# A change to a kernel

A Trainium2 kernel in raw Bass for eight cores. Each change is traced through the code before it is run; then its result is given, and at the end why.

## The inputs

From the reference program:

~~~python
D_MODEL = 1024
BATCH = 8
SEQ = 2048
DEPTH = 1
DEC_BATCH = 128
DEC_SEQ = 8
S5_WIDTH = D_MODEL // 2
S5_GROUP = 16
S5_GROUPS = S5_WIDTH // S5_GROUP
S5_STATE = 64
GM_WIDTH = D_MODEL // 2
GM_HEADS = 8
GM_HEAD_DIM = GM_WIDTH // GM_HEADS
CHUNK = 128
D_FF = ((8 * D_MODEL // 3 + 127) // 128) * 128
CONV_W = 3
IN_COLS = S5_WIDTH + 2 * GM_WIDTH + 2 * D_MODEL
EPS = 1e-6
def setup_inputs(seed: int = 0) -> dict:
    key = jax.random.key(seed)
    ks = jax.random.split(key, 40)
    f32 = jnp.float32
    def nrm(k, shape, scale):
        return jax.random.normal(k, shape, f32) * scale
    n_idx = jnp.arange(S5_STATE, dtype=f32)
    return {
        'x_prompt': nrm(ks[0], (BATCH, SEQ, D_MODEL), 1.0),
        'x_sample': nrm(ks[1], (DEC_BATCH, DEC_SEQ, D_MODEL), 1.0),
        'c_prompt': nrm(ks[2], (BATCH, D_MODEL), 1.0),
        'c_sample': nrm(ks[3], (DEC_BATCH, D_MODEL), 1.0),
        'state_ssm_re': nrm(ks[4], (DEPTH, DEC_BATCH, S5_GROUPS, S5_STATE), 0.5),
        'state_ssm_im': nrm(ks[5], (DEPTH, DEC_BATCH, S5_GROUPS, S5_STATE), 0.5),
        'state_ffn_conv': nrm(ks[6], (DEPTH, DEC_BATCH, CONV_W - 1, 2 * D_FF), 1.0),
        'norm1_g': 1.0 + nrm(ks[7], (DEPTH, D_MODEL), 0.02),
        'norm2_g': 1.0 + nrm(ks[8], (DEPTH, D_MODEL), 0.02),
        'w_ada': nrm(ks[9], (DEPTH, D_MODEL, 6 * D_MODEL), 0.3 * D_MODEL ** -0.5),
        'b_ada': nrm(ks[10], (DEPTH, 6 * D_MODEL), 0.02),
        'w_in': nrm(ks[11], (DEPTH, D_MODEL, IN_COLS), D_MODEL ** -0.5),
        's5_a_re': -0.5 + nrm(ks[12], (DEPTH, S5_GROUPS, S5_STATE), 0.01),
        's5_a_im': jnp.pi * n_idx + nrm(ks[13], (DEPTH, S5_GROUPS, S5_STATE), 0.01),
        's5_log_dt': jax.random.uniform(ks[14], (DEPTH, S5_GROUPS), f32, math.log(1e-3), math.log(1e-1)),
        's5_b_re': nrm(ks[15], (DEPTH, S5_GROUPS, S5_STATE, S5_GROUP), (2.0 * S5_GROUP) ** -0.5),
        's5_b_im': nrm(ks[16], (DEPTH, S5_GROUPS, S5_STATE, S5_GROUP), (2.0 * S5_GROUP) ** -0.5),
        's5_c_re': nrm(ks[17], (DEPTH, S5_GROUPS, S5_GROUP, S5_STATE), (2.0 * S5_STATE) ** -0.5),
        's5_c_im': nrm(ks[18], (DEPTH, S5_GROUPS, S5_GROUP, S5_STATE), (2.0 * S5_STATE) ** -0.5),
        's5_d': nrm(ks[19], (DEPTH, S5_GROUPS, S5_GROUP), 0.5),
        'w_s5_glu': nrm(ks[20], (DEPTH, S5_WIDTH, 2 * D_MODEL), S5_WIDTH ** -0.5),
        'b_s5_glu': nrm(ks[21], (DEPTH, 2 * D_MODEL), 0.02),
        'gm_ln_g': 1.0 + nrm(ks[22], (DEPTH, GM_WIDTH), 0.02),
        'gm_ln_b': nrm(ks[23], (DEPTH, GM_WIDTH), 0.02),
        'gm_w_sp': nrm(ks[24], (DEPTH, GM_HEADS, CHUNK, CHUNK), CHUNK ** -0.5),
        'gm_b_sp': 1.0 + nrm(ks[25], (DEPTH, GM_HEADS, CHUNK), 0.02),
        'w_gm_out': nrm(ks[26], (DEPTH, GM_WIDTH, D_MODEL), GM_WIDTH ** -0.5),
        'w_out': nrm(ks[27], (DEPTH, D_MODEL, D_MODEL), D_MODEL ** -0.5),
        'w_up': nrm(ks[28], (DEPTH, D_MODEL, 2 * D_FF), D_MODEL ** -0.5),
        'w_conv': nrm(ks[29], (DEPTH, CONV_W, 2 * D_FF), CONV_W ** -0.5),
        'b_conv': nrm(ks[30], (DEPTH, 2 * D_FF), 0.02),
        'w_down': nrm(ks[31], (DEPTH, D_FF, D_MODEL), D_FF ** -0.5),
        'final_g': 1.0 + nrm(ks[32], (D_MODEL,), 0.02),
    }
~~~

## The kernel

This version passes the check below. Parts that the changes do not touch are left out, as marked.

~~~python
import contextlib
import math
import numpy as np
import concourse.bass as bass
import concourse.mybir as mybir
from concourse.bass_utils import run_bass_kernel_spmd
F32 = mybir.dt.float32
BF16 = mybir.dt.bfloat16
I32 = mybir.dt.int32
AF = mybir.ActivationFunctionType
ALU = mybir.AluOpType
NCORES = 8
D = 1024
T = 2176
NT = 17
# ... lines 16 to 19 left out
TBS = [(0, 512), (512, 512), (1024, 512), (1536, 512), (2048, 128)]
# ... lines 21 to 27 left out
    def sem(self, name):
        s = self.nc.alloc_semaphore(name=name)
        self.used.append(s)
        return s
# ... lines 32 to 37 left out
def stage_front(nc, K):
    pb, pp, ident, hT, uT = K.pb, K.pp, K.ident, K.hT, K.uT
    with contextlib.ExitStack() as ph:
        def mk(name, shape, dt=F32):
            return ph.enter_context(nc.sbuf_tensor(name, list(shape), dt))
        spare = {"h": [K.hT[:].rearrange("p k t -> p (k t)").bitcast(F32), 0], "y": [K.gy5T[:].rearrange("p a b c -> p (a b c)").bitcast(F32), 0],
                 "p": [K.pastT[:].rearrange("p a b c -> p (a b c)"), 0]}
        def lend(home, rows, cols):
            ap, at = spare[home]
            spare[home][1] = at + cols
            return ap[0:rows, at:at + cols]
# ... lines 49 to 61 stand in the diff
        wcn = lend("h", 44, 512).rearrange("p (a b) -> p a b", a=4); bgn = lend("h", 16, 128)
        acol = mk("acol", [128, 3, 16]); dcol = mk("dcol", [128, 4])
        Bre = lend("p", 128, 256).rearrange("p (a b) -> p a b", a=16); Bim = lend("p", 128, 256).rearrange("p (a b) -> p a b", a=16)
        CTr = mk("CTr", [128, 16, 16]); CTi = mk("CTi", [128, 16, 16]); nCTi = mk("nCTi", [128, 16, 16])
# ... lines 66 to 68 left out
        APr = mk("APr", [128, 9, 16]); APi = mk("APi", [128, 9, 16])
        nr = mk("s5nr", [128, 16]); den = mk("s5den", [128, 16]); t16 = mk("s5t16", [128, 16])
        cr = mk("s5cr", [128, 16]); ci = mk("s5ci", [128, 16])
        bbr = lend("p", 128, 256).rearrange("p (a b) -> p a b", a=16); bbi = lend("h", 128, 256).rearrange("p (a b) -> p a b", a=16)
        WP = [lend("y", 128, 2048).rearrange("p (s r a b c) -> p s r a b c", s=2, r=2, a=16, b=2) for i in range(2)]
# ... lines 74 to 89 stand in the diff
        s_c, s_mb = K.sem("p_c_in"), K.sem("p_mod_bias_in")
        s_an, s_C, s_B, s_col = K.sem("p_s5_rows_in"), K.sem("p_C_in"), K.sem("p_B_in"), K.sem("p_columns_in")
        s_wad = [K.sem("p_wada_slot%d" % i) for i in range(2)]
        s_wU = K.sem("p_wU_in")
        s_io, s_zero = K.sem("p_iota"), K.sem("p_zeroed")
        s_v = K.sem("p_dve_step")
        s_id, s_ld = K.sem("p_ident"), K.sem("p_log_dt_rows")
        s_silu, s_acol, s_CT, s_cT, s_wc = K.sem("p_silu"), K.sem("p_s5_columns"), K.sem("p_C_turned"), K.sem("p_cT"), K.sem("p_columns")
        s_dt, s_mag, s_exp = K.sem("p_dt"), K.sem("p_exp_argument"), K.sem("p_exp")
# ... lines 99 to 116 stand in the diff
            return ap.unsqueeze(1).to_broadcast([128, 2, 16, 16])
        def p2(AP, j0):
            return AP[:, j0:j0 + 2, :].unsqueeze(3).to_broadcast([128, 2, 16, 16])
        with nc.Block() as block:
            @block.sync
            def _(e):
# ... lines 123 to 130 left out
                for gi in range(2):
                    sl = slice(gi * 64, (gi + 1) * 64)
                    e.dma_start(out=Bre[sl], in_=K.bre.rearrange("(pr gi) p h -> gi p pr h", gi=2)[gi]).then_inc(s_B, 16)
                    e.dma_start(out=Bim[sl], in_=K.bim.rearrange("(pr gi) p h -> gi p pr h", gi=2)[gi]).then_inc(s_B, 16)
                e.dma_start(out=bada, in_=K.bada.rearrange("(o n) -> o n", o=1)[:, 0:2048].to_broadcast([17, 2048])).then_inc(s_mb, 16)
                e.dma_start(out=g1r, in_=K.g1.rearrange("(o n) -> o n", o=1).to_broadcast([17, D])).then_inc(s_mb, 16)
                for t in range(NX):
                    e.dma_start(out=xt[t][:], in_=K.x[t * 128:(t + 1) * 128, :]).then_inc(s_x[t], 16)
                for k in range(3):
# ... lines 140 to 158 stand in the diff
                    if j >= 2:
                        e.wait_ge(s_mps, j - 1)
                    e.dma_start(out=wad[j % 2][:], in_=cw(K.wada[:, j * 512:(j + 1) * 512])).then_inc(s_wad[j % 2], 16)
                e.iota(io_i, [[1, 128]], base=0, channel_multiplier=-1).then_inc(s_io, 1)
                load_ada(0)
                load_ada(1)
# ... lines 165 to 218 stand in the diff
                e.wait_ge(s_ld, 1)
                for k in range(3):
                    e.transpose(pb[0][:, k * 16:(k + 1) * 16], an[:, k, :, :].rearrange("p a b -> p (a b)"), ident[0:16, 0:16])
                e.transpose(pb[0][:, 48:52], dn, ident[0:4, 0:4]).then_inc(s_tps, 1)
# ... lines 223 to 225 left out
                ins.then_inc(s_tps, 1)
                e.wait_ge(s_C, 64)
                for ri in range(2):
# ... lines 229 to 238 stand in the diff
                    if j >= 2:
                        e.wait_ge(s_mrow, j - 1)
                    for k in range(8):
                        ins = e.matmul(pb[j % 2][0:17, :], K.cT[:, k, :], wad[j % 2][:, k, :], start=(k == 0), stop=(k == 7))
                    ins.then_inc(s_mps, 1)
                def la_kc(sg):
                    e.wait_ge(s_wp, sg + 1)
                    for jj in range(2):
                        i = 2 * sg + jj
                        if i >= 2:
                            e.wait_ge(s_la, i - 1)
                        for q in range(4):
                            for ri in range(2):
                                ins = e.transpose(pp[2 + i % 2][:, (2 * q + ri) * 128:(2 * q + ri + 1) * 128],
                                                  WP[sg % 2][:, jj, ri, 4 * q:4 * q + 4, :, :].rearrange("p a b c -> p (a b c)"), ident[:])
                        ins.then_inc(s_lps, 1)
                        if i >= 2:
                            e.wait_ge(s_kc, i - 1)
                        for q in range(4):
                            for ri in range(2):
                                ins = e.matmul(pb[2 + i % 2][:, q * 128:(q + 1) * 128], WP[sg % 2][:, jj, ri, 4 * q:4 * q + 4, :, :].rearrange("p a b c -> p (a b c)"),
                                               CP[:, ri, 4 * q:4 * q + 4, :, :].rearrange("p a b c -> p (a b c)"), start=(ri == 0), stop=(ri == 1))
                        ins.then_inc(s_kps, 1)
                e.wait_ge(s_acol, 2)
# ... lines 263 to 300 stand in the diff
                e.activation(ct, ct, AF.Silu).then_inc(s_silu, 1)
                e.wait_ge(s_tps, 1)
                e.copy(acol[:], pb[0][:, 0:48].rearrange("p (a b) -> p a b", b=16)).then_inc(s_acol, 1)
                e.copy(dcol[:], pb[0][:, 48:52]).then_inc(s_acol, 1)
# ... lines 305 to 316 left out
                for gi in range(2):
                    sl = halves[gi]
                    e.copy(CTr[sl], src[0][gi]).then_inc(s_CT, 1)
                    e.copy(CTi[sl], src[1][gi]).then_inc(s_CT, 1)
                    e.activation(nCTi[sl], src[1][gi], AF.Identity, scale=-1.0).then_inc(s_CT, 1)
                e.wait_ge(s_zero, 1)
                for gi in range(2):
# ... lines 324 to 367 stand in the diff
                def tt(out, a, b, op):
                    nonlocal n
                    if n:
                        e.wait_ge(s_v, n)
                    e.tensor_tensor(out, a, b, op).then_inc(s_v, 1)
                    n += 1
                def ts(out, a, x, y, op0, op1=None):
                    nonlocal n
                    if n:
                        e.wait_ge(s_v, n)
                    if op1 is None:
                        e.tensor_scalar(out, a, x, None, op0).then_inc(s_v, 1)
                    else:
                        e.tensor_scalar(out, a, x, y, op0, op1).then_inc(s_v, 1)
                    n += 1
# ... lines 383 to 388 left out
                def frac(a, b, ii, last=None):
                    cp(ii, a)
                    cp(b, ii)
                    tt(a, a, b, ALU.subtract)
                    ts(b, a, 0.0, 1.0, ALU.is_lt, ALU.mult)
                    if last is None:
                        tt(a, a, b, ALU.add)
                    else:
                        e.wait_ge(s_v, n)
                        e.tensor_tensor(a, a, b, ALU.add).then_inc(last, 1)
                def cmul(o_re, o_im, a_re, a_im, b_re, b_im, shape):
                    m = int(np.prod(shape))
                    v1 = c1[:, 0:m]; v2 = c2[:, 0:m]
                    if len(shape) == 2:
                        v1 = v1.rearrange("p (a b) -> p a b", b=shape[1]); v2 = v2.rearrange("p (a b) -> p a b", b=shape[1])
# ... lines 404 to 409 left out
                def bck(ap16, m):
                    return ap16.unsqueeze(1).to_broadcast([128, m, 16])
                def mod_row(j):
# ... lines 413 to 424 stand in the diff
                    j0 = 6 - 2 * sg
                    e.wait_ge(s_v, n)
                    if sg:
                        e.wait_ge(s_wp, sg)
# ... lines 429 to 433 left out
                    for ri, op in ((0, ALU.subtract), (1, ALU.add)):
                        e.wait_ge(s_v, n - 2 + 2 * ri if ri == 0 else n)
                        for gi in range(2):
# ... lines 437 to 441 left out
                            else:
                                ins.then_inc(s_wp, 1)
                def kc(i):
                    tau = i_pow(i)
                    bank = pb[2 + i % 2][:].rearrange("p (q c) -> p q c", q=4)
                    m16 = bm16.unsqueeze(1).to_broadcast([128, 4, 128])
                    e.wait_ge(s_kps, i + 1)
# ... lines 449 to 467 stand in the diff
                tt(th[:], aim, dt[:], ALU.mult)
# ... lines 469 to 474 stand in the diff
                cp(ix[:], ix_i[:])
                tt(den[:], are, are, ALU.mult)
# ... lines 477 to 479 left out
                e.reciprocal(den[:], den[:]).then_inc(s_v, 1)
# ... lines 481 to 486 left out
                tt(APr[:, 1, :], mag[:], cs, ALU.mult)
                tt(APi[:, 1, :], mag[:], sn, ALU.mult)
# ... lines 489 to 496 stand in the diff
                tt(cr[:], nr[:], are, ALU.mult)
                tt(t16[:], APi[:, 1, :], aim, ALU.mult)
# ... lines 499 to 501 left out
                tt(t16[:], nr[:], aim, ALU.mult)
                tt(ci[:], ci[:], t16[:], ALU.subtract)
# ... lines 504 to 555 stand in the diff
    pb, ident, uT, gy5T, fin_p = K.pb, K.ident, K.uT, K.gy5T, K.fin_p
    with contextlib.ExitStack() as ph:
        def mk(name, shape, dt=F32):
            return ph.enter_context(nc.sbuf_tensor(name, list(shape), dt))
        LA, LC, KC, small = K.LA, K.LC, K.KC, K.small
        wad = [mk("wadB%d" % i, [128, 8, 512], BF16) for i in range(2)]
        bada = [mk("badaB%d" % i, [17, 512]) for i in range(2)]
        g2r = gy5T[0:17, 3, :, :].rearrange("p c s -> p (c s)").bitcast(F32)[:, 0:D]
        mrow = [mk("mrowB%d" % i, [17, 512]) for i in range(2)]
# ... lines 565 to 582 left out
        s_mps, s_mev, s_mst, s_mrow = K.sem("s_mod_psum"), K.sem("s_mod_evict"), K.sem("s_mod_step"), K.sem("s_mod_row")
# ... lines 584 to 592 left out
        s_v = [K.sem("s_dve_pair%d" % i) for i in range(2)]
# ... lines 594 to 664 left out
                def mod(j):
                    e.wait_ge(s_wad[j % 2], 16 * (j // 2 + 1))
                    if j:
                        e.wait_ge(s_mev, j)
                    for k in range(8):
                        ins = e.matmul(pb[6][0:17, :], K.cT[:, k, :], wad[j % 2][:, k, :], start=(k == 0), stop=(k == 7))
                    ins.then_inc(s_mps, 1)
# ... lines 672 to 823 left out
    pb, ident, hT, ygT = K.pb, K.ident, K.hT, K.ygT
    with contextlib.ExitStack() as ph:
        def mk(name, shape, dt=F32):
            return ph.enter_context(nc.sbuf_tensor(name, list(shape), dt))
# ... lines 828 to 846 left out
        s_ups = K.sem("g_u_psum"); s_u = K.sem("g_u")
# ... lines 848 to 850 left out
        s_mps = K.sem("g_mix_psum"); s_mix = K.sem("g_mix"); s_yg = K.sem("g_yg")
# ... lines 852 to 1016 left out
    pb, hT, ygT, gy5Tf, mergedT, bgl = K.pb, K.hT, K.ygT, K.gy5Tf, K.mergedT, K.bgl
    with contextlib.ExitStack() as ph:
        def mk(name, shape, dt=F32):
            return ph.enter_context(nc.sbuf_tensor(name, list(shape), dt))
# ... lines 1021 to 1105 left out
    pb, pp, mergedT, hT = K.pb, K.pp, K.mergedT, K.hT
    with contextlib.ExitStack() as ph:
        def mk(name, shape, dt=F32):
            return ph.enter_context(nc.sbuf_tensor(name, list(shape), dt))
        NX = 4
        wo = mk("wo", [128, 8, D], BF16)
        gate = [mk("gm_bc%d" % i, [128, D]) for i in range(2)]
        sh = [mk("sh2_bc%d" % i, [128, D]) for i in range(2)]
        gs = [mk("gs2_bc%d" % i, [128, D]) for i in range(2)]
        xt = [mk("xtB%d" % i, [128, D]) for i in range(NX)]
        yg = [mk("yg%d" % i, [128, D]) for i in range(2)]
        xg = mk("xg", [128, D])
        hr = [mk("hrB%d" % i, [128, D], BF16) for i in range(2)]
        eps = mk("eps_b", [128, 1])
        s_w = [K.sem("o_w_half%d" % i) for i in range(2)]
        s_bc = K.sem("o_mod_bc_in")
        s_x = [K.sem("o_x_slot%d" % i) for i in range(NX)]
        s_st = [K.sem("o_store_slot%d" % i) for i in range(NX)]
        s_v = K.sem("o_dve_step")
        s_ps, s_gx, s_x1 = K.sem("o_psum"), K.sem("o_gated"), K.sem("o_x1")
        s_sq, s_sd, s_rc = K.sem("b_sumsq"), K.sem("b_std"), K.sem("b_rstd")
        s_gn, s_h, s_tr, s_ev = K.sem("b_gained"), K.sem("b_rows"), K.sem("b_turned"), K.sem("b_hT")
        def ss(t):
            return K.rs_all[:, NT + t:NT + t + 1]
# ... lines 1130 to 1223 left out
NA, NB, NS = 1024, 1020, 136
def stage_ffn(nc, K):
    pp, ident, h2T, wc, bcv, past = K.pp, K.ident, K.hT, K.wc, K.bcv, K.pastT
    with contextlib.ExitStack() as ph:
        def mk(name, shape, dt=F32):
            return ph.enter_context(nc.sbuf_tensor(name, list(shape), dt))
# ... lines 1230 to 1241 left out
        eps = mk("eps", [128, 1])
        gf = [mk("gf_bc%d" % i, [128, D]) for i in range(2)]
        fg = mk("fg_bc", [128, D])
        s_bc = K.sem("f_gates_in")
# ... lines 1246 to 1260 left out
        s_sq, s_sd, s_rc, s_y = K.sem("f_sumsq"), K.sem("f_std"), K.sem("f_rstd"), K.sem("f_y")
# ... lines 1262 to 1561 left out
def build_program():
# ... lines 1563 to 1569 left out
    with contextlib.ExitStack() as st:
        K = Kern(nc, st)
        K.x = din("x", [T, D])
        K.c = din("c", [17, D])
        K.sre = din("sre", [16, 2048])
        K.sim = din("sim", [16, 2048])
        K.scv = din("scv", [32, 2 * DFF])
        K.g1 = din("norm1_g", [D])
        K.g2 = din("norm2_g", [D])
        K.wada = din("w_ada", [D, 6 * D])
        K.bada = din("b_ada", [6 * D])
        K.win = din("w_in", [D, 3584])
        K.are = din("s5_a_re", [32, 64])
        K.aim = din("s5_a_im", [32, 64])
        K.ldt = din("s5_log_dt", [32])
        K.bre = din("s5_b_re", [32, 64, 16])
        K.bim = din("s5_b_im", [32, 64, 16])
        K.cre = din("s5_c_re", [32, 16, 64])
        K.cim = din("s5_c_im", [32, 16, 64])
        K.sd = din("s5_d", [32, 16])
        K.wglu = din("w_s5_glu", [512, 2048])
        K.bglu = din("b_s5_glu", [2048])
        K.lng = din("gm_ln_g", [512])
        K.lnb = din("gm_ln_b", [512])
        K.wsp = din("gm_w_sp", [8, 128, 128])
        K.bsp = din("gm_b_sp", [8, 128])
        K.wgo = din("w_gm_out", [512, D])
        K.wout = din("w_out", [D, D])
        K.wup = din("w_up", [D, 2 * DFF])
        K.wcv = din("w_conv", [3, 2 * DFF])
        K.bcvd = din("b_conv", [2 * DFF])
        K.wdn = din("w_down", [DFF, D])
        K.fg = din("final_g", [D])
        K.y = dout("y", [T, D])
        K.pre = dout("p_re", [32, 64])
        K.pim = dout("p_im", [32, 64])
        K.pcv = dout("p_conv", [2, 2 * DFF])
        K.sreo = dout("s_re", [16, 2048])
        K.simo = dout("s_im", [16, 2048])
        K.scvo = dout("s_conv", [32, 2 * DFF])
        K.sv = dout("s_v", [128, 512])
        K.x1d = scratch("x1_scratch", [T, D])
        K.scr_tab = scratch("scr_tab", [128, 2, 16, 256])
        K.modrow = scratch("mod_rows", [17, 6 * D])
        K.pp = [st.enter_context(nc.psum_tensor("pp%d" % i, [128, 1024], F32)) for i in range(4)]
        K.pb = [K.pp[i // 2][:, (i % 2) * 512:(i % 2 + 1) * 512] for i in range(8)]
        K.ident = K.sb("ident", [128, 128])
        K.identb = K.sb("identb", [128, 128], BF16)
        K.pastT = K.sb("pastT", [128, 44, 17, 2])
        K.wc = K.sb("wc", [128, 44, 3])
        K.bcv = K.sb("bcv", [128, 44])
        K.bgl = K.sb("bgl", [128, 16])
        K.rs_all = K.sb("rs_all", [128, 4 * NT])
        K.junk = K.sb("junk", [128, D], BF16)
        K.hT = K.sb("hT", [128, 8, T], BF16)
        with contextlib.ExitStack() as mix:
            def mk(name, shape, dt=F32):
                return mix.enter_context(nc.sbuf_tensor(name, list(shape), dt))
# ... lines 1628 to 1668 left out
        sl = slice(16 * i, 16 * i + 16)
# ... lines 1670 to 1690 left out
    s_v = np.concatenate([r[i]["s_v"].reshape(16, 8, 512) for i in range(NCORES)], axis=0)[None]
    outs = (y_p, y_s, p_re, p_im, p_cv, s_re, s_im, s_cv, s_v)
    return tuple(np.ascontiguousarray(o, dtype=np.float32) for o in outs)
~~~

## The check

Each version is built for the chip and then run in the instruction-level simulator with its race detector on. The run must end, and the outputs must be finite and agree with the reference within bounds. A version can fail by a data race, a semaphore race, a deadlock, NaN or inf, wrong values, a read of memory that it has not written, or a refusal by the build. The simulator fills memory that was never written with NaN and refuses most reads of bytes that still belong to an earlier tile.

## Change 1, to the kernel above

~~~diff
--- before.py
+++ after.py
@@ -49,13 +49,12 @@
         ct = lend("h", 17, D)
         wad = [mk("wad%d" % i, [128, 8, 512], BF16) for i in range(2)]
         bada = lend("h", 17, 2048); g1r = lend("h", 17, D)
-        mrow = [lend("h", 17, 512) for i in range(2)]
-        gs = [mk("gs_bc%d" % i, [128, D]) for i in range(2)]
-        sh = [mk("sh_bc%d" % i, [128, D]) for i in range(2)]
-        wU = mk("wU", [128, 8, 512], BF16)
-        NX = 3
+        mrow = [lend("h", 17, 512) for i in range(4)]
+        modT = mk("modT", [128, 16, 17])
+        wU = wad[0]
+        NX = 8
         xt = [mk("xt%d" % i, [128, D]) for i in range(NX)]
-        hr = [mk("hr%d" % i, [128, D], BF16) for i in range(2)]
+        dg = [mk("dg%d" % i, [128, 128]) for i in range(NX)]
         eps = mk("eps_a", [128, 1]); nhalf = mk("nhalf", [128, 1])
         an = lend("h", 16, 384).rearrange("p (a b c) -> p a b c", a=3, b=2); ldn = lend("h", 16, 2); dn = lend("h", 4, 128)
         Cn = [lend("h", 128, 512).rearrange("p (a b c) -> p a b c", a=4, b=2) for i in range(2)]
@@ -74,16 +73,15 @@
         CP = mk("CP", [128, 2, 16, 2, 16])
         wvt = mk("wvt", [128, 2048])
         wv = [wvt[:, i * 512:(i + 1) * 512].rearrange("p (s a b) -> p s a b", s=2, a=16) for i in range(4)]
-        tp1 = mk("tp1", [128, 1024])
-        lv = [tp1[:, i * 512:(i + 1) * 512].rearrange("p (s a b) -> p s a b", s=2, a=16) for i in range(2)]
-        bm16 = lend("h", 128, 128); ktmp = lend("h", 128, 512).rearrange("p (a b) -> p a b", a=4)
-        ti1, ti2, io_i = (lend("h", 128, 128).bitcast(I32) for i in range(3))
+        smt = [wvt[:, i * 512:(i + 1) * 512].rearrange("p (k n j) -> p k n j", k=4, j=8) for i in range(2)]
+        bm16 = mk("bm16", [128, 128])[:]; ktmp = mk("ktmp", [128, 4, 128])
+        ti1, ti2, io_i = (mk("s5ti%d" % i, [128, 128], I32)[:] for i in range(3))
         ix_i = mk("ix_i", [128, 16], I32); ix = mk("ix", [128, 16])
         ph2 = mk("ph2", [128, 2, 16]); phB = mk("phB", [128, 16]); phI = mk("phI", [128, 16], I32)
-        F = mk("F", [128, 2, 2, 16, 16]); FB = wvt[:, 0:1024]
+        F = mk("F", [128, 3, 16, 16]); FB = wvt[:, 0:768]
         E = [mk("E%d" % i, [128, 1024]) for i in range(2)]
-        FI = E[0][:].bitcast(I32)
-        Ff = F[:].rearrange("p a b c d -> p (a b c d)")
+        FI = E[0][:, 0:768].bitcast(I32)
+        Ff = F[:].rearrange("p a b c -> p (a b c)")
         are, aim = acol[:, 0, :], acol[:, 1, :]
         sn, cs = ang[:, 0, :], ang[:, 1, :]
         R8 = K.small[:, 0, :]
@@ -99,18 +97,15 @@
         s_ang, s_sin = K.sem("p_angle"), K.sem("p_sin")
         s_tps = K.sem("p_turned_psum")
         s_mps, s_mrow = K.sem("p_mod_psum"), K.sem("p_mod_row")
-        s_rowo = [K.sem("p_mod_row_out%d" % i) for i in range(2)]
-        s_bc = K.sem("p_mod_bc_in")
-        s_pw = K.sem("p_powers")
+        s_rtp, s_modT = K.sem("p_mod_turned"), K.sem("p_modT")
         s_wp, s_lps, s_kps, s_la, s_kc = K.sem("p_WP"), K.sem("p_LA_psum"), K.sem("p_KC_psum"), K.sem("p_LA"), K.sem("p_KC")
-        s_lc = K.sem("p_LC_step")
-        s_fa, s_fs = K.sem("p_factor_angle"), K.sem("p_factor_sin")
-        s_tb = K.sem("p_table_step")
-        s_tbo = [K.sem("p_table_out%d" % i) for i in range(2)]
+        s_fa = K.sem("p_factor_angle")
+        s_ta, s_ts = K.sem("p_table_angle"), K.sem("p_table_sin")
+        s_to = [K.sem("p_table_out%d" % i) for i in range(2)]
         s_x = [K.sem("a_x_slot%d" % i) for i in range(NX)]
-        s_sq, s_sd, s_rc = K.sem("a_sumsq"), K.sem("a_std"), K.sem("a_rstd")
-        s_gn, s_h, s_tr, s_ev = K.sem("a_gained"), K.sem("a_rows"), K.sem("a_turned"), K.sem("a_hT")
-        s_ups, s_ua, s_ud = K.sem("u_psum"), K.sem("u_evict_act"), K.sem("u_evict_dve")
+        s_sq, s_sd, s_rc, s_dg = K.sem("a_sumsq"), K.sem("a_std"), K.sem("a_rstd"), K.sem("a_diag")
+        s_tr, s_eva, s_evd, s_smp = K.sem("a_turned"), K.sem("a_hT_act"), K.sem("a_hT_dve"), K.sem("a_sample_gained")
+        s_ups, s_ua = K.sem("u_psum"), K.sem("u_evict")
         def ss(t):
             return K.rs_all[:, t:t + 1]
         def w2(ap):
@@ -140,19 +135,19 @@
                     e.dma_start(out=wcn[:, k, :], in_=K.wcv[k].rearrange("(c p) -> c p", p=128)).then_inc(s_col, 16)
                 e.dma_start(out=wcn[:, 3, :], in_=K.bcvd.rearrange("(c p) -> c p", p=128)).then_inc(s_col, 16)
                 e.dma_start(out=bgn, in_=K.bglu.rearrange("(c p) -> c p", p=128)).then_inc(s_col, 16)
-                for j in range(4):
-                    e.wait_ge(s_mrow, j + 1)
-                    e.dma_start(out=K.modrow[:, j * 512:(j + 1) * 512], in_=mrow[j % 2]).then_inc(s_rowo[j % 2], 16)
-                    if j % 2:
-                        e.wait_ge(s_rowo[0], 8 * (j + 1))
-                        e.wait_ge(s_rowo[1], 8 * (j + 1))
-                        dst = sh if j == 1 else gs
-                        c0 = (j // 2) * D
-                        e.dma_start(out=dst[0][:], in_=K.modrow[0:1, c0:c0 + D].to_broadcast([128, D])).then_inc(s_bc, 16)
-                        e.dma_start(out=dst[1][:], in_=K.modrow[1:17, c0:c0 + D].unsqueeze(1).to_broadcast([16, 8, D])).then_inc(s_bc, 16)
+                def table_out(qq):
+                    for ti in range(2):
+                        e.wait_ge(s_ts, 2 * qq + ti + 1)
+                        e.dma_start(out=K.scr_tab[:, ti, qq * 4:(qq + 1) * 4, :], in_=E[ti][:].rearrange("p (a c) -> p a c", c=256)).then_inc(s_to[ti], 16)
                 for t in range(NX, NT):
-                    e.wait_ge(s_h, t - NX + 1)
+                    e.wait_ge(s_tr, 8 * ((t - NX) // 4 + 1))
                     e.dma_start(out=xt[t % NX][:], in_=K.x[t * 128:(t + 1) * 128, :]).then_inc(s_x[t % NX], 16)
+                    if t == 11 or t == 15:
+                        table_out(t // 4 - 2)
+                table_out(2)
+                table_out(3)
+                e.wait_ge(s_to[0], 64)
+                e.wait_ge(s_to[1], 64)
             @block.gpsimd
             def _(e):
                 def load_ada(j):
@@ -165,54 +160,10 @@
                 e.iota(ti1, [[1, 8], [0, 16]], base=0, channel_multiplier=0).then_inc(s_io, 1)
                 e.iota(ti2, [[0, 128]], base=0, channel_multiplier=1).then_inc(s_io, 1)
                 e.iota(ix_i[:], [[1, 16]], base=0, channel_multiplier=0).then_inc(s_io, 1)
-                e.memset(CP[:], 0.0).then_inc(s_zero, 1)
-                e.memset(WP[0], 0.0).then_inc(s_zero, 1)
-                e.memset(WP[1], 0.0).then_inc(s_zero, 1)
-                e.memset(K.LC[:], 0.0).then_inc(s_zero, 1)
                 load_ada(2)
                 load_ada(3)
+                e.wait_ge(s_mps, 3)
                 e.dma_start(out=wU[:], in_=cw(K.win[:, 0:512])).then_inc(s_wU, 16)
-                e.wait_ge(s_zero, 4)
-                e.wait_ge(s_pw, 1)
-                e.wait_ge(s_CT, 6)
-                n = 0
-                for jg in range(4):
-                    for ri in range(2):
-                        x_, y_ = (CTr, CTi) if ri == 0 else (nCTi, CTr)
-                        if n:
-                            e.wait_ge(s_lc, n)
-                        e.tensor_tensor(lv[0], p2(APr, 2 * jg + 1), w2(x_[:]), ALU.mult).then_inc(s_lc, 1)
-                        e.tensor_tensor(lv[1], p2(APi, 2 * jg + 1), w2(y_[:]), ALU.mult).then_inc(s_lc, 1)
-                        n += 2
-                        e.wait_ge(s_lc, n)
-                        for gi in range(2):
-                            sl = slice(gi * 64, (gi + 1) * 64)
-                            e.tensor_tensor(K.LC[sl, 2 * jg:2 * jg + 2, ri, :, gi * 16:(gi + 1) * 16], lv[0][sl], lv[1][sl], ALU.subtract).then_inc(s_lc, 1)
-                            n += 1
-                e.wait_ge(s_fs, 1)
-                e.wait_ge(s_lc, n)
-                m = 0
-                v1 = tp1[:].rearrange("p (a b c) -> p a b c", b=16, c=16)
-                for qq in range(4):
-                    q4 = slice(4 * qq, 4 * qq + 4)
-                    S1, C1 = (F[:, i, 0, q4, :].unsqueeze(2).to_broadcast([128, 4, 16, 16]) for i in range(2))
-                    S16, C16 = (F[:, i, 1, q4, :].unsqueeze(3).to_broadcast([128, 4, 16, 16]) for i in range(2))
-                    for ti, (a0, b0, a1, b1, op) in enumerate(((S16, C1, C16, S1, ALU.add), (C16, C1, S16, S1, ALU.subtract))):
-                        if m:
-                            e.wait_ge(s_tb, m)
-                        if qq:
-                            e.wait_ge(s_tbo[ti], 16 * qq)
-                        v0 = E[ti][:].rearrange("p (a b c) -> p a b c", b=16, c=16)
-                        e.tensor_tensor(v0, a0, b0, ALU.mult).then_inc(s_tb, 1)
-                        e.tensor_tensor(v1, a1, b1, ALU.mult).then_inc(s_tb, 1)
-                        m += 2
-                        e.wait_ge(s_tb, m)
-                        e.tensor_tensor(E[ti][:], E[ti][:], tp1[:], op).then_inc(s_tb, 1)
-                        m += 1
-                        e.wait_ge(s_tb, m)
-                        e.dma_start(out=K.scr_tab[:, ti, qq * 4:(qq + 1) * 4, :], in_=E[ti][:].rearrange("p (a c) -> p a c", c=256)).then_inc(s_tbo[ti], 16)
-                e.wait_ge(s_tbo[0], 64)
-                e.wait_ge(s_tbo[1], 64)
             @block.tensor
             def _(e):
                 e.wait_ge(s_id, 1)
@@ -229,10 +180,6 @@
                     for b in range(4):
                         ins = e.transpose(pb[2 + ri][:, b * 128:(b + 1) * 128], Cn[ri][:, b, :, :].rearrange("p a b -> p (a b)"), ident[:])
                 ins.then_inc(s_tps, 1)
-                e.wait_ge(s_col, 80)
-                for k in range(4):
-                    e.transpose(pb[4][:, k * 44:(k + 1) * 44], wcn[:, k, :], ident[0:44, 0:44])
-                e.transpose(pb[4][:, 176:192], bgn, ident[0:16, 0:16]).then_inc(s_tps, 1)
                 e.wait_ge(s_cT, 1)
                 def mod(j):
                     e.wait_ge(s_wad[j % 2], 16 * (j // 2 + 1))
@@ -263,38 +210,68 @@
                 mod(0)
                 mod(1)
                 e.wait_ge(s_CT, 10)
-                e.wait_ge(s_wc, 3)
                 la_kc(0)
+                la_kc(1)
                 mod(2)
-                la_kc(1)
-                mod(3)
                 la_kc(2)
                 la_kc(3)
-                for step in range(NT + 2):
-                    t = step
-                    if t < NT:
-                        e.wait_ge(s_h, t + 1)
-                        if t >= 2:
-                            e.wait_ge(s_ev, t - 1)
-                        else:
-                            e.wait_ge(s_mrow, 4)
+                mod(3)
+                e.wait_ge(s_mrow, 4)
+                for i in range(16):
+                    ins = e.transpose(pb[0][:, i * 17:(i + 1) * 17], mrow[i // 4][:, (i % 4) * 128:(i % 4 + 1) * 128], ident[0:17, 0:17])
+                ins.then_inc(s_rtp, 1)
+                e.wait_ge(s_col, 80)
+                for k in range(4):
+                    e.transpose(pb[1][:, k * 44:(k + 1) * 44], wcn[:, k, :], ident[0:44, 0:44])
+                e.transpose(pb[1][:, 176:192], bgn, ident[0:16, 0:16]).then_inc(s_rtp, 1)
+                def turn(b):
+                    for k in range(8):
+                        g = 8 * b + k
+                        if b == 0 and k == 0:
+                            e.wait_ge(s_modT, 1)
+                        if b == 0 and k == 1:
+                            e.wait_ge(s_wc, 3)
+                        if b == 0 and k == 2:
+                            e.wait_ge(s_kc, 12)
+                        if g >= 4:
+                            e.wait_ge(s_eva if g % 2 == 0 else s_evd, (g - 4) // 2 + 1)
+                        for tt in range(4):
+                            t = 4 * b + tt
+                            if k == 0:
+                                e.wait_ge(s_dg, t + 1)
+                            ins = e.matmul(pb[g % 4][:, tt * 128:(tt + 1) * 128], xt[t % NX][:, k * 128:(k + 1) * 128], dg[t % NX][:], start=True, stop=True)
+                        ins.then_inc(s_tr, 1)
+                def turn_sample():
+                    e.wait_ge(s_dg, 17)
+                    e.wait_ge(s_eva, 16)
+                    e.wait_ge(s_evd, 16)
+                    for k in range(8):
+                        ins = e.matmul(pb[k // 4][:, (k % 4) * 128:(k % 4 + 1) * 128], xt[0][:, k * 128:(k + 1) * 128], dg[0][:], start=True, stop=True)
+                        if k % 4 == 3:
+                            ins.then_inc(s_tr, 1)
+                def proj(b):
+                    t0, tn = TBS[b]
+                    if b < 4:
+                        e.wait_ge(s_eva, 4 * b + 4)
+                        e.wait_ge(s_evd, 4 * b + 4)
+                    else:
+                        e.wait_ge(s_smp, 4)
+                    if b == 0:
+                        e.wait_ge(s_wU, 16)
+                        e.wait_ge(s_la, 8)
+                    for q in range(4):
+                        if b:
+                            e.wait_ge(s_ua, 4 * (b - 1) + q + 1)
                         for k in range(8):
-                            ins = e.transpose(pb[t % 2].bitcast(BF16)[:, k * 128:(k + 1) * 128], hr[t % 2][:, k * 128:(k + 1) * 128], K.identb[:])
-                        ins.then_inc(s_tr, 1)
-                    t = step - 1
-                    if t >= 0 and (t % 4 == 3 or t == 16):
-                        b = t // 4
-                        t0, tn = TBS[b]
-                        e.wait_ge(s_ev, t + 1)
-                        if b == 0:
-                            e.wait_ge(s_wU, 16)
-                            e.wait_ge(s_la, 8)
-                        for q in range(4):
-                            if b:
-                                e.wait_ge(s_ua if q % 2 == 0 else s_ud, 2 * (b - 1) + q // 2 + 1)
-                            for k in range(8):
-                                ins = e.matmul(pb[4 + q][:, 0:tn], wU[:, k, q * 128:(q + 1) * 128], hT[:, k, t0:t0 + tn], start=(k == 0), stop=(k == 7))
-                            ins.then_inc(s_ups, 1)
+                            ins = e.matmul(pb[4 + q][:, 0:tn], wU[:, k, q * 128:(q + 1) * 128], hT[:, k, t0:t0 + tn], start=(k == 0), stop=(k == 7))
+                        ins.then_inc(s_ups, 1)
+                turn(0)
+                for b in range(1, 4):
+                    turn(b)
+                    proj(b - 1)
+                turn_sample()
+                proj(3)
+                proj(4)
             @block.scalar
             def _(e):
                 e.wait_ge(s_c, 16)
@@ -324,44 +301,67 @@
                     sl = halves[gi]
                     e.copy(CP[sl, 0, :, gi, :], src[0][gi]).then_inc(s_CT, 1)
                     e.activation(CP[sl, 1, :, gi, :], src[1][gi], AF.Identity, scale=-1.0).then_inc(s_CT, 1)
-                e.wait_ge(s_tps, 4)
-                e.copy(K.wc[:], pb[4][:, 0:132].rearrange("p (k c) -> p c k", c=44)).then_inc(s_wc, 1)
-                e.copy(K.bcv[:], pb[4][:, 132:176]).then_inc(s_wc, 1)
-                e.copy(K.bgl[:], pb[4][:, 176:192]).then_inc(s_wc, 1)
                 def square(t):
                     e.wait_ge(s_x[t % NX], 16 * (t // NX + 1))
                     if t:
                         e.wait_ge(s_sq, t)
                     e.activation(K.junk[:], xt[t % NX][:], AF.Square, accum_out=ss(t)).then_inc(s_sq, 1)
+                def root(t):
+                    e.wait_ge(s_sq, t + 1)
+                    e.activation(ss(t), ss(t), AF.Sqrt, scale=1.0 / D, bias=eps[:, 0:1]).then_inc(s_sd, 1)
                 def la(i):
                     e.wait_ge(s_lps, i + 1)
                     e.copy(K.LA[:, :, 7 - i_pow(i), :, :], pp[2 + i % 2][:].rearrange("p (q r c) -> p q r c", q=4, r=2)).then_inc(s_la, 1)
-                for t in range(NX):
+                def table(qq):
+                    for ti in range(2):
+                        e.wait_ge(s_ta, 2 * qq + ti + 1)
+                        e.activation(E[ti][:], E[ti][:], AF.Sin, scale=-6.28318, bias=nhalf[:, 0:1]).then_inc(s_ts, 1)
+                def evict(b):
+                    for k in range(0, 8, 2):
+                        g = 8 * b + k
+                        e.wait_ge(s_tr, g + 1)
+                        if g == 0:
+                            e.wait_ge(s_modT, 1)
+                        e.activation(hT[:, k, b * 512:(b + 1) * 512], pb[g % 4], AF.Identity, bias=modT[:, k, 0:1], scale=modT[:, 8 + k, 0:1]).then_inc(s_eva, 1)
+                def u_evict(b):
+                    t0, tn = TBS[b]
+                    for q in range(4):
+                        e.wait_ge(s_ups, 4 * b + q + 1)
+                        e.copy(uT[:, q, :, t0 // 8:(t0 + tn) // 8], pb[4 + q][:, 0:tn].rearrange("p (c s) -> p s c", s=8)).then_inc(s_ua, 1)
+                for t in range(4):
                     square(t)
                 for i in range(4):
                     la(i)
-                e.wait_ge(s_fa, 1)
-                e.activation(Ff, Ff, AF.Sin, scale=6.28318, bias=nhalf[:, 0:1]).then_inc(s_fs, 1)
+                table(0)
+                for t in range(4, 6):
+                    square(t)
                 for i in range(4, 8):
                     la(i)
-                for step in range(NT + 5):
-                    t = step
-                    if t < NT:
-                        if t >= NX:
+                for t in range(6, 8):
+                    square(t)
+                for t in range(8):
+                    root(t)
+                e.wait_ge(s_rtp, 1)
+                e.copy(modT[:], pb[0][:, 0:272].rearrange("p (a b) -> p a b", b=17)).then_inc(s_modT, 1)
+                e.wait_ge(s_rtp, 2)
+                e.copy(K.wc[:], pb[1][:, 0:132].rearrange("p (k c) -> p c k", c=44)).then_inc(s_wc, 1)
+                e.copy(K.bcv[:], pb[1][:, 132:176]).then_inc(s_wc, 1)
+                e.copy(K.bgl[:], pb[1][:, 176:192]).then_inc(s_wc, 1)
+                evict(0)
+                for b in range(1, 4):
+                    if b > 1:
+                        for t in range(4 * b, 4 * b + 4):
                             square(t)
-                        e.wait_ge(s_sq, t + 1)
-                        e.activation(ss(t), ss(t), AF.Sqrt, scale=1.0 / D, bias=eps[:, 0:1]).then_inc(s_sd, 1)
-                    t = step - 2
-                    if 0 <= t < NT:
-                        e.wait_ge(s_tr, t + 1)
-                        e.copy(hT[:, :, t * 128:(t + 1) * 128], pb[t % 2].bitcast(BF16).rearrange("p (k c) -> p k c", c=128)).then_inc(s_ev, 1)
-                    t = step - 4
-                    if t >= 0 and (t % 4 == 3 or t == 16):
-                        b = t // 4
-                        t0, tn = TBS[b]
-                        for q in (0, 2):
-                            e.wait_ge(s_ups, 4 * b + q + 1)
-                            e.copy(uT[:, q, :, t0 // 8:(t0 + tn) // 8], pb[4 + q][:, 0:tn].rearrange("p (c s) -> p s c", s=8)).then_inc(s_ua, 1)
+                            root(t)
+                    evict(b)
+                    u_evict(b - 1)
+                    if b < 3:
+                        table(b)
+                square(16)
+                root(16)
+                u_evict(3)
+                table(3)
+                u_evict(4)
             @block.vector
             def _(e):
                 n = 0
@@ -413,12 +413,11 @@
                     e.wait_ge(s_mps, j + 1)
                     sl = slice(j * 512, (j + 1) * 512)
                     if j < 2:
-                        e.tensor_tensor(mrow[j % 2], pb[j % 2][0:17, :], bada[:, sl], ALU.add).then_inc(s_mrow, 1)
+                        e.tensor_tensor(mrow[j], pb[j % 2][0:17, :], bada[:, sl], ALU.add).then_inc(s_mrow, 1)
                         return
-                    e.wait_ge(s_rowo[j % 2], 16)
-                    tt(mrow[j % 2], pb[j % 2][0:17, :], bada[:, sl], ALU.add)
+                    tt(mrow[j], pb[j % 2][0:17, :], bada[:, sl], ALU.add)
                     e.wait_ge(s_v, n)
-                    e.scalar_tensor_tensor(mrow[j % 2], mrow[j % 2], 1.0, g1r[:, (j - 2) * 512:(j - 1) * 512], ALU.add, ALU.mult).then_inc(s_mrow, 1)
+                    e.scalar_tensor_tensor(mrow[j], mrow[j], 1.0, g1r[:, (j - 2) * 512:(j - 1) * 512], ALU.add, ALU.mult).then_inc(s_mrow, 1)
                 def wp_group(sg):
                     nonlocal n
                     W = WP[sg % 2]
@@ -449,19 +448,58 @@
                     if tau:
                         e.tensor_tensor(K.KC[:, :, tau, :], bank, m16, ALU.mult).then_inc(s_kc, 1)
                         return
-                    e.tensor_tensor(ktmp, bank, m16, ALU.mult).then_inc(s_kc, 1)
+                    e.tensor_tensor(ktmp[:], bank, m16, ALU.mult).then_inc(s_kc, 1)
                     e.wait_ge(s_kc, i + 1)
                     for q in range(4):
                         e.scalar_tensor_tensor(K.KC[:, q, 0, :], ident[:], dcol[:, q:q + 1], ktmp[:, q, :], ALU.mult, ALU.add).then_inc(s_kc, 1)
+                def lc_group(jg):
+                    nonlocal n
+                    e.wait_ge(s_v, n)
+                    for i, (A_, C_) in enumerate(((APr, CTr), (APi, CTi), (APr, nCTi), (APi, CTr))):
+                        e.tensor_tensor(wv[i], p2(A_, 2 * jg + 1), w2(C_[:]), ALU.mult).then_inc(s_v, 1)
+                    n += 4
+                    for ri in range(2):
+                        e.wait_ge(s_v, n - 2 + 2 * ri if ri == 0 else n)
+                        for gi in range(2):
+                            sl = slice(gi * 64, (gi + 1) * 64)
+                            e.tensor_tensor(K.LC[sl, 2 * jg:2 * jg + 2, ri, :, gi * 16:(gi + 1) * 16], wv[2 * ri][sl], wv[2 * ri + 1][sl], ALU.subtract).then_inc(s_v, 1)
+                            n += 1
+                def table_angle(qq):
+                    f16 = F[:, 0, 4 * qq:4 * qq + 4, :].unsqueeze(3).to_broadcast([128, 4, 16, 16])
+                    for ti in range(2):
+                        f1 = F[:, 1 + ti, 4 * qq:4 * qq + 4, :].unsqueeze(2).to_broadcast([128, 4, 16, 16])
+                        if qq:
+                            e.wait_ge(s_to[ti], 16 * qq)
+                        tt(E[ti][:].rearrange("p (a b c) -> p a b c", b=16, c=16), f16, f1, ALU.add)
+                    for ti in range(2):
+                        e.wait_ge(s_v, n - 1 + ti)
+                        e.scalar_tensor_tensor(E[ti][:], E[ti][:], 1.0, E[ti][:], ALU.is_ge, ALU.subtract).then_inc(s_ta, 1)
+                def diag(t):
+                    e.wait_ge(s_sd, t + 1)
+                    e.reciprocal(ss(t), ss(t)).then_inc(s_rc, 1)
+                    if t >= NX:
+                        e.wait_ge(s_tr, 8 * ((t - NX) // 4 + 1))
+                    e.wait_ge(s_rc, t + 1)
+                    e.tensor_scalar(dg[t % NX][:], ident[:], ss(t), None, ALU.mult).then_inc(s_dg, 1)
+                def evict(b):
+                    for k in range(1, 8, 2):
+                        g = 8 * b + k
+                        e.wait_ge(s_tr, g + 1)
+                        if g == 1:
+                            e.wait_ge(s_modT, 1)
+                        e.tensor_scalar(hT[:, k, b * 512:(b + 1) * 512], pb[g % 4], modT[:, 8 + k, 0:1], modT[:, k, 0:1], ALU.mult, ALU.add).then_inc(s_evd, 1)
                 e.wait_ge(s_io, 1)
                 e.tensor_single_scalar(ident[:], io_i, 0, ALU.is_equal).then_inc(s_id, 1)
-                e.wait_ge(s_an, 64)
-                e.tensor_copy(an[:, 2, :, :], ldn.unsqueeze(2).to_broadcast([16, 2, 64])).then_inc(s_ld, 1)
                 e.memset(eps[:], EPS).then_inc(s_v, 1)
                 e.memset(nhalf[:], -3.14159).then_inc(s_v, 1)
                 n = 2
+                e.memset(CP[:], 0.0).then_inc(s_zero, 1)
+                e.wait_ge(s_an, 64)
+                e.tensor_copy(an[:, 2, :, :], ldn.unsqueeze(2).to_broadcast([16, 2, 64])).then_inc(s_ld, 1)
                 e.wait_ge(s_id, 1)
                 cp(K.identb[:], ident[:])
+                e.memset(WP[0], 0.0).then_inc(s_zero, 1)
+                e.memset(WP[1], 0.0).then_inc(s_zero, 1)
                 e.wait_ge(s_dt, 1)
                 e.tensor_tensor(mag[:], are, dt[:], ALU.mult).then_inc(s_mag, 1)
                 e.tensor_tensor(R8, are, dt[:], ALU.mult).then_inc(s_mag, 1)
@@ -469,6 +507,8 @@
                 ts(ang[:, 0, :], th[:], 1.0 / TWO_PI, 0.5, ALU.mult, ALU.add)
                 ts(ang[:, 1, :], th[:], 1.0 / TWO_PI, 0.75, ALU.mult, ALU.add)
                 frac(ang[:], angB, angI.bitcast(I32), s_ang)
+                e.memset(K.LC[:], 0.0).then_inc(s_v, 1)
+                n += 1
                 e.wait_ge(s_io, 4)
                 ts(ti2, ti2, 4, None, ALU.arith_shift_right)
                 tt(bm16, ti1, ti2, ALU.is_equal)
@@ -489,8 +529,7 @@
                 cmul(APr[:, 2, :], APi[:, 2, :], APr[:, 1, :], APi[:, 1, :], APr[:, 1, :], APi[:, 1, :], [16])
                 cmul(APr[:, 3:5, :], APi[:, 3:5, :], APr[:, 1:3, :], APi[:, 1:3, :], bck(APr[:, 2, :], 2), bck(APi[:, 2, :], 2), [2, 16])
                 cmul(APr[:, 5:9, :], APi[:, 5:9, :], APr[:, 1:5, :], APi[:, 1:5, :], bck(APr[:, 4, :], 4), bck(APi[:, 4, :], 4), [4, 16])
-                e.wait_ge(s_v, n)
-                e.tensor_scalar(K.small[:, 1, :], APi[:, 8, :], -1.0, None, ALU.mult).then_inc(s_pw, 1)
+                ts(K.small[:, 1, :], APi[:, 8, :], -1.0, None, ALU.mult)
                 cp(K.small[:, 2, :], APr[:, 8, :])
                 cp(K.small[:, 3, :], APi[:, 8, :])
                 ts(nr[:], APr[:, 1, :], -1.0, None, ALU.add)
@@ -504,52 +543,63 @@
                 tt(ci[:], ci[:], den[:], ALU.mult)
                 e.wait_ge(s_B, 64)
                 cmul(bbr, bbi, cr[:].unsqueeze(2).to_broadcast([128, 16, 16]), ci[:].unsqueeze(2).to_broadcast([128, 16, 16]), Bre, Bim, [16, 16])
-                e.wait_ge(s_mb, 32)
                 e.wait_ge(s_zero, 3)
                 wp_group(0)
-                mod_row(0)
                 wp_group(1)
-                mod_row(1)
-                kc(0)
-                kc(1)
+                e.wait_ge(s_wp, 2)
                 ts(ph2[:, 0, :], th[:], 8.0 / TWO_PI, None, ALU.mult)
                 frac(ph2[:, 0, :], phB[:], phI[:])
                 ts(ph2[:, 1, :], ph2[:, 0, :], 16.0, None, ALU.mult)
                 frac(ph2[:, 1, :], phB[:], phI[:])
-                tt(FB[:, 0:512].rearrange("p (w a b) -> p w a b", w=2, b=16), ph2[:].unsqueeze(3).to_broadcast([128, 2, 16, 16]),
-                   ix[:].unsqueeze(1).unsqueeze(1).to_broadcast([128, 2, 16, 16]), ALU.mult)
-                ts(Ff[:, 0:512], FB[:, 0:512], 0.5, None, ALU.add)
-                ts(Ff[:, 512:1024], FB[:, 0:512], 0.75, None, ALU.add)
-                frac(Ff, FB, FI, s_fa)
-                mod_row(2)
-                wp_group(2)
+                ixb = ix[:].unsqueeze(1).to_broadcast([128, 16, 16])
+                tt(F[:, 0], ph2[:, 1, :].unsqueeze(2).to_broadcast([128, 16, 16]), ixb, ALU.mult)
+                tt(F[:, 1], ph2[:, 0, :].unsqueeze(2).to_broadcast([128, 16, 16]), ixb, ALU.mult)
+                ts(F[:, 2], F[:, 1], 0.75, None, ALU.add)
+                ts(F[:, 1], F[:, 1], 0.5, None, ALU.add)
+                frac(Ff, FB, FI)
+                kc(0)
+                kc(1)
+                e.wait_ge(s_mb, 32)
+                mod_row(0)
+                mod_row(1)
                 kc(2)
                 kc(3)
-                mod_row(3)
+                wp_group(2)
                 wp_group(3)
+                table_angle(0)
+                mod_row(2)
                 for i in range(4, 8):
                     kc(i)
-                for step in range(NT + 5):
-                    t = step
-                    if t < NT:
-                        sm = int(t == 16)
-                        e.wait_ge(s_sd, t + 1)
-                        e.reciprocal(ss(t), ss(t)).then_inc(s_rc, 1)
-                        e.wait_ge(s_rc, t + 1)
-                        if t == 0:
-                            e.wait_ge(s_bc, 64)
-                        e.scalar_tensor_tensor(xt[t % NX][:], xt[t % NX][:], ss(t), gs[sm][:], ALU.mult, ALU.mult).then_inc(s_gn, 1)
-                        e.wait_ge(s_gn, t + 1)
-                        if t >= 2:
-                            e.wait_ge(s_tr, t - 1)
-                        e.tensor_tensor(hr[t % 2][:], xt[t % NX][:], sh[sm][:], ALU.add).then_inc(s_h, 1)
-                    t = step - 4
-                    if t >= 0 and (t % 4 == 3 or t == 16):
-                        b = t // 4
-                        t0, tn = TBS[b]
-                        for q in (1, 3):
-                            e.wait_ge(s_ups, 4 * b + q + 1)
-                            e.tensor_copy(uT[:, q, :, t0 // 8:(t0 + tn) // 8], pb[4 + q][:, 0:tn].rearrange("p (c s) -> p s c", s=8)).then_inc(s_ud, 1)
+                lc_group(0)
+                for t in range(4):
+                    diag(t)
+                mod_row(3)
+                for t in range(4, 8):
+                    diag(t)
+                lc_group(1)
+                evict(0)
+                table_angle(1)
+                evict(1)
+                for t in range(8, 12):
+                    diag(t)
+                lc_group(2)
+                evict(2)
+                table_angle(2)
+                for t in range(12, 16):
+                    diag(t)
+                evict(3)
+                diag(16)
+                lc_group(3)
+                e.wait_ge(s_v, n)
+                for h in range(2):
+                    e.wait_ge(s_tr, 33 + h)
+                    gs_ = modT[:, 8 + 4 * h:12 + 4 * h, 1:17].unsqueeze(3).to_broadcast([128, 4, 16, 8])
+                    e.tensor_tensor(smt[h], pb[h].rearrange("p (k n j) -> p k n j", k=4, j=8), gs_, ALU.mult).then_inc(s_smp, 1)
+                for h in range(2):
+                    e.wait_ge(s_smp, h + 1)
+                    sh_ = modT[:, 4 * h:4 * h + 4, 1:17].unsqueeze(3).to_broadcast([128, 4, 16, 8])
+                    e.tensor_tensor(hT[:, 4 * h:4 * h + 4, 2048:T].rearrange("p k (n j) -> p k n j", j=8), smt[h], sh_, ALU.add).then_inc(s_smp, 1)
+                table_angle(3)
 def i_pow(i):
     return 6 - 2 * (i // 2) + i % 2
 def stage_s5(nc, K):
~~~

### Trace

1. The diff, in order.
 - Buffers: `mrow` grows from 2 to 4 slices in home `h`. `gs`, `sh`, `hr`, `tp1` and `lv` go. `modT` [128,16,17] and eight `dg` come in, `wU = wad[0]`, and `xt` has 8 slots. `bm16`, `ktmp`, `ti1`, `ti2` and `io_i` leave `h`. `smt` lies on `wvt`, and `F` is [128,3,16,16].
 - Semaphores: `s_rowo`, `s_bc`, `s_pw`, `s_lc`, `s_fs`, `s_tb`, `s_tbo`, `s_gn`, `s_h`, `s_ev` and `s_ud` go. `s_rtp`, `s_modT`, `s_ta`, `s_ts`, `s_to`, `s_dg`, `s_eva`, `s_evd` and `s_smp` come in.
 - sync: no modulation round trip through DRAM; x reload waits on `s_tr`; `table_out` added.
 - gpsimd: memsets, LC and tables leave; the `wU` load waits `s_mps` 3.
 - tensor: modulation rows are turned, x is turned by a diagonal matmul in pb[0..3], projection in pb[4..7].
 - scalar: `table`, `evict`, `u_evict`. vector: memsets, `lc_group`, `table_angle`, `diag`, `evict`, sample columns.

2. Space. Home `h` holds 8·2176·2/4 = 8704 columns. `mrow` adds 1024; `bm16` 128, `ktmp` 512 and three of 128 leave, also 1024, so the total is unchanged. Own SBUF bytes per partition: removed 8192+8192+8192+4096+4096+1024 = 33792; added 1088+20480+4096+512+2048+1536 = 29760. The stage shrinks by 4032.

3. Can `wU` overwrite weights still being read? `wad[0]` holds j=0 and j=2. `load_ada(2)` precedes `e.wait_ge(s_mps, 3)` on gpsimd, and the third increment is on the last matmul of `mod(2)`. The Trainium skill's TensorE page says matmuls complete in program order. `mod(3)` reads `wad[1]`. The DMA casts fp32 to bf16 and is issued from gpsimd, where a cast is allowed. Closed by that wait.

4. Memsets moved to the vector queue. CP's is the first `s_zero` increment, and scalar waits 1 before filling CP; it depends only on `s_io` 1, so no cycle. Both WP memsets precede `e.wait_ge(s_zero, 3)`. LC's memset increments `s_v` with `n += 1`; `lc_group` starts with `e.wait_ge(s_v, n)`. `eps` and `nhalf` count 2, as `n = 2` says.

5. `lc_group`. Four products give n+4; `ri=0` waits n-2, the first two; two writes follow; `ri=1` waits all. The pairs are APr·CTr−APi·CTi and APr·nCTi−APi·CTr, as before. Is CTr complete? PE waits `s_CT` 10 before `la_kc(0)`, and vector has met `s_kps` 8 in `kc(7)` before `lc_group(0)`. That also orders the last `wp_group` reader of `wv`, whose increment is `s_wp`.

6. `FB` sits on `wvt` while `wp_group(1)` read it: the new `e.wait_ge(s_wp, 2)` and the `s_v` waits come first. `wp_group(2)` and `(3)` refill WP after `kc(3)`, so `s_kps` 4 says both old groups were read.

7. Table mathematics. F[:,0] is 16·phase·i, F[:,1] is phase·i+0.5, F[:,2] phase·i+0.75; 0.75 is formed before 0.5 is added in place. After `frac` each is about [0,1], so the sum lies in [0,2]. `(E>=1)-E` gives minus the fraction; scale −6.28318 and bias −3.14159 give sin(2πf−π), within ±3.14159. The 0.5 and 0.75 offsets give sine and cosine, at ti 0 and 1 as before. All 1024 columns of E are written. `FI` on E[0] is finished by `frac`'s `s_v` chain before `table_angle(0)`. `table_angle(qq)` waits `s_to[ti]` 16·qq before rewriting.

8. Modulation. `s_mrow` reaches 4 after `mod_row(3)`. Sixteen transposes of [17,128] fill 272 columns of pb[0]; i=0..7 are shifts, 8..15 gains. pb[0] and pb[1] were read by `mod_row(2)` and `(3)` first. The wc columns go to pb[1] and `s_rtp` 2. Only the fourth `s_tps` increment and its old waiter vanished.

9. Diagonal turn. Out[channel, token] = x·rstd. Four matmuls with start and stop share a bank; each finishes at once in disjoint columns, and by the PSUM page start clears bits, not data, so the earlier quarters survive.
 Banks: g=0 waits `s_modT` 1, g=1 `s_wc` 3, g=2 `s_kc` 12. Is 12 reachable? Seven `kc` calls give 1 and i=6 (tau 0) gives 5: 12. g=4 waits `s_eva` 1 (g=0), g=5 `s_evd` 1 (g=1), g=31 `s_evd` 14 (g=27).

10. Does an hT eviction hit lent bytes still in use? Scalar's g=0 writes k=0 over `ct` and part of `bada`. It needs `s_tr` 1, whose matmul follows `s_mrow` 4 and `s_modT`, and scalar has waited `s_rtp` 2, after the last `wcn` and `bgn` reads. Vector's g=1 follows `s_wc` 3 on PE. `bbi` was consumed before `s_wp` 4. `bm16` and `ktmp`, needed late, now have their own tiles.

11. Slots of `xt` and `dg`. t=8..11 wait `s_tr` 8 (turn 0 read slots 0..3), t=12..15 wait 16, t=16 waits 24 (turn 2 used slot 0 for t=8). Scalar's square reads precede through `s_sq`, `s_sd`, `s_dg` to PE. `s_x[0]` is waited to 48 at t=16: three loads.

12. Sample block. `turn_sample` waits `s_eva` 16 and `s_evd` 16 before pb[0], pb[1], raising `s_tr` to 33 and 34. `smt` on `wvt` follows `e.wait_ge(s_v, n)` after `lc_group(3)`. Each product has one PSUM input. modT[...,1:17] broadcast over 8 matches token 8n+j. `s_smp` goes 1,2 for products and 3,4 for sums on one in-order engine; `proj(4)` waits 4.

13. Deadlock, early. Scalar's `table(0)` sits before la(4); it needs `table_angle(0)`, which needs `kc(3)`, which needs la(0), la(1) and mrow 0 and 1 only. PE i=6 needs `s_la` 5, after `table(0)`, and `s_kc` 5, from `kc(4)` after `mod_row(2)`, which needs `mod(2)`, already placed before `la_kc(2)`. `diag(0)` needs the roots after la(7), which needs i=7, fed by `kc(5)`.

14. Deadlock, loop. `table_angle(1)` needs `table_out(0)`, behind x 8..11 at `s_tr` 8, which vector's `evict(0)` already met. `table(1)` follows `u_evict(0)`, whose `proj(0)` needs turn(1), whose vector evictions come after `table_angle(1)`; that needs only `table(0)`. Middle: squares 8..11 follow `table(1)`, then diag 8..11, turn(2), `evict(2)`, and `table_angle(2)` needs `table_out(1)`, fed by `table(1)`. Last: `square(16)` and `root(16)` precede `u_evict(3)`, so `turn_sample` can run; `table_angle(3)` follows the sample sums and waits 48 from `table_out(2)`; then `table(3)`, then `table_out(3)` and 64. No cycle.

15. Projection. `proj(0)` waits `s_la` 8 for pp[2], pp[3], and `s_wU`. Later blocks wait `s_ua` 4(b−1)+q+1, matching scalar's four per block.

16. Lines 66 to 68 (probably c1 and c2) are left out, as are the inner waits of `wp_group`; they stand before `tp1`'s old definition or are unaltered. No printed line still names a removed buffer or semaphore.

17. Weighing. No fault was found. The riskiest access is `evict(0)` writing hT over lent rows; `e.wait_ge(s_rtp, 2)` on scalar and `e.wait_ge(s_wc, 3)` on PE close it. The forecast is a pass, the remaining doubt being the detector's strictness and the unseen lines.

Verdict before the run: it passes the check (chance of passing: 84 in 100).

### Result

The version passed the check. It also gave the right result on a Trainium2 chip.

## Why change 1 passed

A near version deadlocked:

~~~text
DeadlockException: Deadlock detected!
simulate(): machine quiescent with 5 timeline(s) still parked — deadlock:
  Core 0: DVE waits for ACT, ACT waits for DVE.
  Core 0: DVE is stuck at I-1379 (EventSemaphore, just before kernel.py:477): a_std (Sem148) is 16 and must be >= 17. ACT I-937 (Activation, kernel.py:311) would add 1, but comes 8 instructions after I-929, where ACT is stuck.
  Core 0: ACT is stuck at I-929 (EventSemaphore, just before kernel.py:318): p_table_angle (Sem135) is 6 and must be >= 7. DVE I-1411 (TensorScalarPtr, kernel.py:474) would add 1, but comes 32 instructions after I-1379, where DVE is stuck; 1 more instruction would add to it.
[cut]
~~~

From that version to this one:

~~~diff
--- before.py
+++ after.py
@@ -356,8 +356,10 @@
                     evict(b)
                     u_evict(b - 1)
-                    table(b)
+                    if b < 3:
+                        table(b)
                 square(16)
                 root(16)
                 u_evict(3)
+                table(3)
                 u_evict(4)
             @block.vector
~~~

The easiest place to break is the ring between scalar and vector at the end. On vector, `diag(16)` opens with `e.wait_ge(s_sd, t + 1)`, that is 17, and stands before the sample sums and `table_angle(3)`. `s_sd` reaches 17 only with `root(16)` on scalar, and `table(3)` there needs `s_ta` 7, which only `table_angle(3)` gives. So `root(16)` must stand before `table(3)`.

The change keeps that order: `if b < 3:` takes `table(3)` out of the loop, and it runs after `square(16)`, `root(16)` and `u_evict(3)`.

The near version called `table(b)` for b=3 before `square(16)`. Its message is that ring: DVE stuck with `a_std` at 16, needing 17, and ACT with `p_table_angle` at 6, needing 7, each count coming after the instruction that is stuck on the other engine.

The new place closes no other ring. `u_evict(3)` needs `proj(3)`, after `turn_sample`, which needs `s_dg` 17, and so `root(16)`. `table_angle(3)` waits for `s_to` 48 from `table_out(2)`, which is fed by `table(2)` and stands on sync after the load of t=16, itself behind `s_tr` 24. `u_evict(4)` needs `s_smp` 4, which vector raises before `table_angle(3)`.

The rule, from the code and the message, is that an engine queue stops at its first unmet wait. The chip also gave the right result.

The trace in hindsight. The forecast was right. Step 14 decided it: it put `root(16)` before `table(3)`, though without quoting `if b < 3:`, and step 17 ranked `evict(0)` as riskiest instead.

False steps:
- Step 10: g=0 writes "over `ct` and part of `bada`". It writes 512 bf16 tokens, columns 0 to 255 of `h`; `ct` holds 0 to 1023, so `bada` is untouched.
- Step 13: "la(0), la(1) and mrow 0 and 1 only". `s_kps` 4 also needs `s_kc` 2, `s_wp` 2 and `s_CT` 10.
- Step 13: `la(7)` "needs i=7, fed by `kc(5)`". `la(7)` waits for `s_lps` 8, which PE raises before its wait for `s_kc` 6 at i=7, so `kc(4)` is enough for it.
- Step 14: `table_angle(1)` "needs only `table(0)`". It also needs `table_out(0)`, behind `s_tr` 8, as the same step says earlier.

Step 16 guessed at left-out lines, and step 5 leaned on the partly printed `wp_group`. The pass settles step 17's doubts about the detector and the unseen lines for this run.

To carry over. When work that two engines hand back and forth is moved into a pipelined loop, write out each engine's order for the last trip and check that each engine raises every count the other waits for before its own wait on what the other does after that, as `root(16)` must come before `table(3)` here.
